# State-space layer with gated output, then rotary attention, on one core

A Trainium2 kernel in Tile, and a series of changes to it. Each change is traced through the code, then its result is given.

The kernel normalises 256 rows of 1024, runs a diagonal complex state-space layer in chunks of `T = 4` steps, gates it with a GLU, and passes the result to an attention layer. `Program` records every engine call on stand-in tiles, orders the calls, and emits them so that a real tile is made when its name is first used. Matmuls and transposes go to the PSUM tiles `acc`, `uz` and `wide`, two buffers each; ACT and DVE copy them out, GPSIMD does powers, memsets and some elementwise work, and SP carries most loads. SBUF names such as "Y", "yT" and "zz" are reused by tiles of different phases, so a later tile takes the slot after the accesses of the earlier one. Other order comes from data dependencies and the semaphores generated for them.

## The inputs

The reference program's inputs, by name, type and shape:

~~~text
x: float32 [1, 256, 1024]
norm_g: float32 [2, 1024]
ssm_w_in: float32 [1, 1024, 2048]
ssm_a_re: float32 [1, 64, 64]
ssm_a_im: float32 [1, 64, 64]
ssm_log_dt: float32 [1, 64]
ssm_b_re: float32 [1, 64, 64, 16]
ssm_b_im: float32 [1, 64, 64, 16]
ssm_c_re: float32 [1, 64, 16, 64]
ssm_c_im: float32 [1, 64, 16, 64]
ssm_d: float32 [1, 1024]
ssm_w_glu: float32 [1, 1024, 1024]
ssm_b_glu: float32 [1, 1024]
ssm_w_out: float32 [1, 1024, 1024]
attn_w_in: float32 [1, 1024, 4096]
attn_q_gain: float32 [1, 128]
attn_k_gain: float32 [1, 128]
attn_w_out: float32 [1, 1024, 1024]
~~~

## The kernel

This version passes the check below. Parts that the changes do not touch are left out, as marked.

~~~python
import math
from contextlib import ExitStack, contextmanager
import numpy as np
import concourse.bass as bass
import concourse.tile as tile
from concourse import mybir
from concourse._compat import with_exitstack
import concourse._compat as _compat
def _warn_once_fixed(msg, *args, **kwargs):
    pass
_compat.warn_once_per_call_stack = _warn_once_fixed
_compat.log.warn_once_per_call_stack = _warn_once_fixed
F = mybir.dt.float32
FR = mybir.dt.float32r
I32 = mybir.dt.int32
AF = mybir.ActivationFunctionType
OP = mybir.AluOpType
ADD, SUB, MUL, MAX, MIN = OP.add, OP.subtract, OP.mult, OP.max, OP.min
D = 1024
S = 256
NG, NC, NP = 64, 16, 64
T = 4
M = S // T
H = 8
HD = 128
ROT = 32
EPS = 1e-6
MAGIC = 12582912.0
TWO_PI = float(np.float32(6.2831845))
C_ID, C_PM, C_K, C_RE, C_M, C_RU, C_I16, C_PD, C_CS, C_MK = 0, 128, 192, 196, 198, 262, 518, 534, 598, 726
C_N = 854
# ... lines 32 to 58 left out
class Program:
    MARK = {"PE": 0, "DVE": 1, "ACT": 2, "POOL": 3, "SP": 4}
    ISSUE = {"SP": 620, "ACT": 650, "POOL": 1050}
    def __init__(self, sbuf, psum, paper):
        self.sbuf, self.psum, self.paper = sbuf, psum, paper
        self.ops, self.seen = [], {}
        self.turn, self.sizes, self.stand, self.last, self.prev, self.users, self.got = {}, {}, {}, {}, {}, {}, {}
        self.open, self.gone, self.log = None, set(), []
    def tile(self, shape, dt=F, name=None, bufs=1, psum=False):
# ... lines 68 to 73 left out
        t = self.paper.dram_tensor(f"{slot}_as_{k}", (128, size), dt).ap()
# ... lines 75 to 83 left out
    def real(self, x):
        if not hasattr(x, "tensor") or x.tensor.name not in self.stand:
            return x
        name = x.tensor.name
        if name not in self.got:
            slot, dt, size, psum = self.stand[name]
            self.got[name] = (self.psum if psum else self.sbuf).tile([128, size], dt, name=slot)
        t = self.got[name]
        y = bass.AP(tensor=t.tensor, offset=x.offset, ap=[list(d) for d in x.ap])
        return y if y.dtype == x.dtype else y.bitcast(x.dtype)
    def engine(self, handle, name):
        prog = self
        class Handle:
            def __getattr__(self, method):
                return lambda *a, **k: prog.add(handle, name, method, a, k)
        return Handle()
    @staticmethod
    def region(x):
        row = int(np.prod(x.tensor.shape[1:]))
        p, f = divmod(int(x.offset), row)
        idx = np.zeros(1, np.int64) + f
        for step, n in list(x.ap)[1:]:
            if step:
                idx = (idx[:, None] + step * np.arange(n)[None, :]).ravel()
        bits = np.zeros(row, np.uint8)
        bits[idx] = 1
        return x.tensor.name, p, p + x.ap[0][1], int.from_bytes(np.packbits(bits).tobytes(), "big")
# ... lines 111 to 197 left out
    def fixed(self):
        self.chain = {}
        yield
        self.chain = None
    @contextmanager
    def group(self):
        self.grouping, self.open = True, None
        yield
        self.grouping, self.open = False, None
    def lag(self, a, b, kind):
        if kind < 0:
            return None
        if a.nbytes:
            return 1800 if a.nbytes > 500000 else 1000
        if a.eng == b.eng:
            return SAME[a.eng] if kind else 0
        return LAG.get((a.eng, b.eng), 70)
# ... lines 215 to 299 left out
    def emit(self):
        for o in self.order():
            for handle, method, a, k in o.calls:
                getattr(handle, method)(*map(self.real, a), **{q: self.real(v) for q, v in k.items()})
RATE = 270
TICK, BUSY = 10240 / 3, 3600
SAME = {"PE": 0, "DVE": 127, "ACT": 140, "POOL": 95, "SP": 0}
LAG = {("ACT", "PE"): 250, ("ACT", "POOL"): 170, ("DVE", "ACT"): 128, ("DVE", "PE"): 230, ("DVE", "POOL"): 155,
       ("PE", "ACT"): 196, ("PE", "DVE"): 196}
ROUNDS = 6
NUDGES = ()
WARM = 12
ROT_B = (0, 1, 2, 3)
ROT_A, ROT_I, ROT_G = (1, 2, 3), (1, 2, 3), ()
LATE = 3
NX, NP_, NZ, NT, NS = 3, 4, 3, 2, 3
TURNS = 3
NQ = 2
N2 = 2
EV = ()
EV_G = ()
YZ_G = True
YL_G = ()
ADD_G = ()
PB_G = ()
HALVES = False
GLU_K = (0, 2, 1, 3, 4, 6, 5, 7)
@with_exitstack
def body(ctx: ExitStack, tc: tile.TileContext, x, norm_g, w_in1, a_re, a_im, log_dt, b_re, b_im,
# ... lines 329 to 331 left out
    prog = Program(ctx.enter_context(tc.tile_pool(name="sb", bufs=1)),
                   ctx.enter_context(tc.tile_pool(name="psum", bufs=1, space=bass.MemoryType.PSUM)),
                   type(nc)("TRN2", target_bir_lowering=False, num_devices=1))
    V, A, G = prog.engine(nc.vector, "DVE"), prog.engine(nc.scalar, "ACT"), prog.engine(nc.gpsimd, "POOL")
    PE, SP = prog.engine(nc.tensor, "PE"), prog.engine(nc.sync, "SP")
    tile_ = prog.tile
    def ap(t, off, dims):
        return bass.AP(tensor=t.tensor, offset=t.offset + off, ap=[list(d) for d in dims])
    def tt(e, o, a, b, op):
        e.tensor_tensor(out=o, in0=a, in1=b, op=op)
    def stt(e, o, a, s, b, op0, op1):
        e.scalar_tensor_tensor(o, a, s, b, op0=op0, op1=op1)
    def ts(e, o, a, s1, s2=None, op0=MUL, op1=None):
        if op1 is None:
            e.tensor_scalar(o, a, s1, None, op0=op0)
        else:
            e.tensor_scalar(o, a, s1, s2, op0=op0, op1=op1)
    def act(o, i, f=AF.Copy, **k):
        A.activation(o, i, f, **k)
    def bc(a, shape):
        return a.to_broadcast(shape)
    def acc():
        return tile_([128, 512], F, name="acc", bufs=2, psum=True)
    def uz():
        return tile_([128, 512], F, name="uz", bufs=2, psum=True)
    def wide():
        return tile_([128, 1024], F, name="wide", bufs=2, psum=True)
    plan = []
    raw, whl = {}, {}
    def plan_rows(w, width, col0, k):
        plan.append(ap(w, k * 128 * width + col0, [[width, 128], [1, 1024]]))
    def plan_n(w, width, col0):
        plan.append(ap(w, col0, [[width, 128], [128 * width, 8], [1, 128]]))
    def plan_cols(w, width, col0, k):
        plan.append(ap(w, 2 * k * 128 * width + col0, [[width, 128], [128 * width, 2], [1, 512]]))
# ... lines 367 to 382 left out
    AHEAD = 4
    def raw_tile(i):
        if i < 16:
            return tile_([128, 1024], F, name=("zh", "zl")[i % 2], bufs=NZ)
        return tile_([128, 1024], F, name="wr", bufs=AHEAD)
    def load_to(n):
        while state["load"] < min(n, len(plan)):
            i = state["load"]
            state["load"] += 1
            raw[i] = raw_tile(i)
            src = plan[i]
            dst = raw[i]
            if len(src.ap) == 3:
                dst = dst.rearrange("p (k n) -> p k n", k=src.ap[1][1])
            SP.dma_start(dst, src)
    def split_part(i, c0, c1):
        if i not in whl:
            load_to(i + 1)
            own = i % 2
            whl[i] = (tile_([128, 1024], FR, name="zh" if own else "X", bufs=NZ if own else NX),
                      tile_([128, 1024], FR, name="zl" if own else "xp", bufs=NZ if own else NP_))
        hi, lo = (w[:, c0:c1] for w in whl[i])
        act(hi, raw[i][:, c0:c1])
        tt(V, lo, raw[i][:, c0:c1], hi.bitcast(F), SUB)
    def split_to(n):
        while state["split"] < min(n, len(plan)):
            i = state["split"]
            state["split"] += 1
            split_part(i, 0, 1024)
            load_to(i + AHEAD)
    def mm3(o, lt, rt, start, stop):
        (lh, ll), (rh, rl) = lt, rt
        with prog.group():
            PE.matmul(o, lh, rh, start=start, stop=False)
            PE.matmul(o, lh, rl, start=False, stop=False)
            PE.matmul(o, ll, rh, start=False, stop=stop)
    _n = [0]
    def tmp(n, bufs=1):
        return tile_([128, 1024], F, name=n, bufs=bufs)
    def small(shape, dt=F):
        _n[0] += 1
        return tile_(shape, dt, name=f"s{_n[0]}")
# ... lines 425 to 428 left out
    V.memset(mhalf, -0.5)
    pw0 = acc()
    with prog.group():
        for q in range(WARM):
            PE.matmul(pw0[:, 0:128], warm, warm, start=True, stop=True)
    nat = tile_([128, 5120], F, name="Y")
    bn, cn = nat[:64, 0:2048], nat[:64, 2048:4096]
    an, ldn = nat[:64, 4096:4224], nat[:32, 4224:4226]
    vn, vb = nat[:16, 4256:4384], nat[32:40, 4256:4384]
    cst = tile_([128, C_N], F, name="cst")
    x8 = tile_([128, 2, D], F, name="zz")
    def x_load(q, i, c0, c1):
        q.dma_start(x8[:, i, c0:c1], ap(x, i * 128 * D + c0, [[D, 128], [1, c1 - c0]]))
    with prog.fixed():
        G.dma_start(vn, ap(norm_g, 0, [[128, 16], [1, 128]]))
        G.dma_start(vb, ap(b_glu, 0, [[128, 8], [1, 128]]))
    with prog.fixed():
        x_load(SP, 0, 0, 256)
        A.dma_start(cst[:, :C_K], consts[:, :C_K])
# ... lines 448 to 460 left out
        for r, w in enumerate((b_re, b_im)):
            SP.dma_start(bn[32 * r:32 * r + 32], ap(w, 0, [[2048, 32], [1, 2048]]))
        load_to(4)
        x_load(SP, 0, 512, 1024)
# ... lines 465 to 467 left out
        for r, w in enumerate((c_re, c_im)):
            for j2 in range(2):
                SP.dma_start(cn[32 * r:32 * r + 32].rearrange("q (c j p) -> q c j p", c=16, j=2)[:, :, j2],
                             ap(w, 1024 * j2, [[2048, 32], [64, 16], [1, 64]]))
        SP.dma_start(cst[:, C_RU:], consts[:, C_RU:])
    dsk = small([64, 64])
    G.memset(dsk, 0.0)
    G.dma_start(dsk[:, 48:64], ap(d_skip, 0, [[16, 64], [1, 16]]))
    ident = cst[:, C_ID:C_ID + 128]
    perm = cst[:64, C_PM:C_PM + 64]
    def side(x):
        return slice(64 * x, 64 * x + 64)
    mask = cst[:, C_MK:C_MK + 128]
    def rstd(ss, n, both=False):
        w = ss.shape[-1]
        ms = small([128, w])
        ts(V, ms, ss, 1.0 / n, EPS, MUL, ADD)
        r = small([128, w])
        G.tensor_tensor(out=r, in0=ms, in1=bc(mhalf, [128, w]), op=OP.pow)
        return (ms, r) if both else r
    pt = acc()
    vec = tile_([128, 24], F, name="vec")
    PE.transpose(pt[:, 256:272], vn, ident[:16, :16])
    V.tensor_copy(vec[:, 0:16], pt[:, 256:272])
    xT = tile_([128, 8, S], F, name="ah")
    def x_turn8(k):
        p = wide()[:, :S]
        with prog.group():
            for i in range(2):
                PE.transpose(p[:, 128 * i:128 * i + 128], x8[:, i, 128 * k:128 * k + 128], ident)
        pm = p.rearrange("p (m s) -> p s m", s=4)
        act(xT[:, k].rearrange("p (s m) -> p s m", s=4), pm, AF.Copy, scale=vec[:, k:k + 1])
    with prog.fixed():
        x_turn8(0)
        x_turn8(1)
    x_turn8(2)
    x_turn8(3)
    bct = tile_([128, 2, 2, 32, 16], F, name="yT")
    bt, ct_ = bct[:, 0], bct[:, 1]
    def b_turn():
        p = wide()
        pv = p.rearrange("p (c x) -> p c x", c=16)
        for c in range(16):
            PE.transpose(pv[:, c], bn[:, c::16], perm)
        act(bt.rearrange("p r q c -> p (r q) c"), pv.rearrange("p c x -> p x c"))
    prog.push = 20000
    b_turn()
    prog.push = 0
    for k in range(4, 8):
        x_turn8(k)
    prog.push = 20000
    PE.transpose(pt[:, 0:64], an, perm)
    for j2 in range(2):
        PE.matmul(pt[side(j2), 64:96], bc(ldn[:, j2:j2 + 1], [32, 64]), perm[:32, :32], start=True, stop=True)
    prog.push = 0
    sa, sb, sx = tmp("t1", 2), tmp("t2", N2), tmp("X", NX)
    def cut(t, o, *dims):
        n = int(np.prod(dims))
        v = t[:, o:o + n]
        if len(dims) == 2:
            return v.rearrange("p (a b) -> p a b", a=dims[0])
        if len(dims) == 3:
            return v.rearrange("p (a b c) -> p a b c", a=dims[0], b=dims[1])
        return v
    lx, n1, n2, r1, r2, p1, dt, th, num, den, dn, iv, nr = (cut(sa, 32 * q, 32) for q in range(13))
    ts(V, lx, pt[:, 64:96], -87.0, 88.0, MAX, MIN)
    L = small([128, 2, 32])
    ts(V, n1, lx, 1.0 / math.log(2.0), MAGIC, MUL, ADD)
    act(L.rearrange("p a b -> p (a b)"), pt[:, 0:64])
    ts(V, n2, n1, MAGIC, op0=SUB)
    ln_hi = 0.693359375
    stt(V, r1, n2, -ln_hi, lx, MUL, ADD)
    stt(V, r2, n2, ln_hi - math.log(2.0), r1, MUL, ADD)
    pw = small([128, 32], I32)
    ts(V, pw, n2, 8388608.0, 127.0 * 8388608.0, MUL, ADD)
    ts(V, p1, r2, 1.0 / 5040.0)
    for f in (720.0, 120.0, 24.0, 6.0, 2.0, 1.0):
        stt(V, p1, p1, 1.0 / f, r2, ADD, MUL)
    stt(V, dt, p1, 1.0, pw.bitcast(F), ADD, MUL)
    LD = cut(sa, 832, 2, 32)
    tt(V, LD, L, bc(dt[:, None, :], [128, 2, 32]), MUL)
    act(th, LD[:, 0], AF.Tanh, scale=0.5)
    tau = small([128, 32])
    ts(V, tau, LD[:, 1], 1.0 / (2.0 * math.pi))
    an2 = cut(sb, 0, 2, 4, 32)
    kv = cst[:, C_K:C_K + 4]
    tt(V, an2[:, 1], bc(tau[:, None, :], [128, 4, 32]), bc(kv[:, :, None], [128, 4, 32]), MUL)
    ts(V, an2[:, 0], an2[:, 1], 0.25, op0=ADD)
    ar = cut(sx, 0, 2, 4, 32)
    ts(V, ar, an2, MAGIC, MAGIC, ADD, SUB)
    tt(V, an2, an2, ar, SUB)
    act(ar, an2, AF.Sin, scale=TWO_PI)
    angles = len(prog.ops) - 1
    ts(V, den, th, -1.0, 1.0, MUL, ADD)
    V.reciprocal(num, den)
    mg = small([128, 4, 32])
    stt(V, mg[:, 3], th, 1.0, num, ADD, MUL)
    tt(V, mg[:, 2], mg[:, 3], mg[:, 3], MUL)
    tt(V, mg[:, 0:2], mg[:, 2:4], bc(mg[:, 2:3], [128, 2, 32]), MUL)
    apw = small([128, 2, 4, 32])
    tt(V, apw, ar, bc(mg[:, None], [128, 2, 4, 32]), MUL)
    sq = cut(sx, 512, 2, 32)
    tt(V, sq, L, L, MUL)
    tt(V, dn, sq[:, 0], sq[:, 1], ADD)
    V.reciprocal(iv, dn)
    ts(V, nr, apw[:, 0, 3], -1.0, op0=ADD)
    t1s, t2s = cut(sx, 640, 2, 32), cut(sx, 768, 2, 32)
    tt(V, t1s, L, bc(nr[:, None, :], [128, 2, 32]), MUL)
    tt(V, t2s, L, bc(apw[:, 1, 3:4], [128, 2, 32]), MUL)
    fu = cut(sx, 896, 2, 32)
    tt(V, fu[:, 0], t1s[:, 0], t2s[:, 1], ADD)
    tt(V, fu[:, 1], t2s[:, 0], t1s[:, 1], SUB)
    ax = small([128, 2, 4, 32])
    tt(V, ax[:, :, 3], fu, bc(iv[:, None, :], [128, 2, 32]), MUL)
    m1, m2 = cut(sb, 512, 2, 3, 32), cut(sx, 0, 2, 3, 32)
    for ri, m in ((0, m1), (1, m2)):
        tt(V, m, apw[:, :, 1:4], bc(ax[:, ri, 3][:, None, None, :], [128, 2, 3, 32]), MUL)
    tt(V, ax[:, 0, 0:3], m1[:, 0], m2[:, 1], SUB)
    tt(V, ax[:, 1, 0:3], m1[:, 1], m2[:, 0], ADD)
    ss1 = small([128, 2])
    junk = tmp("t2", N2)
    for i in range(2):
        A.activation(junk, x8[:, i], AF.Square, accum_out=ss1[:, i:i + 1])
        prog.ops[-1].deps[angles] = -1
    rs1 = rstd(ss1, D)
    pv0 = wide()
    PE.transpose(pv0[:, 0:8], vb, ident[32:40, 32:40])
    V.tensor_copy(vec[:, 16:24], pv0[:, 0:8])
    rse = small([128, 2, 2])
    tt(V, rse, bc(rs1[:, :, None], [128, 2, 2]), bc(cst[:, C_RE:C_RE + 2][:, None, :], [128, 2, 2]), MUL)
    for i in range(2):
        PE.matmul(pv0[:, 8:10], cst[:, C_RU + 128 * i:C_RU + 128 * i + 128], rse[:, i], start=(i == 0), stop=(i == 1))
    rum = small([128, 2])
    V.tensor_copy(rum, pv0[:, 8:10])
    def c_turn():
        p = wide()
        pv = p.rearrange("p (c r q) -> p c r q", c=16, r=2)
        for c in range(16):
            PE.transpose(p[:, 64 * c:64 * c + 64], cn[:, 128 * c:128 * c + 128], perm)
        for r in range(2):
            act(ct_[:, r], pv[:, :, r].rearrange("p c q -> p q c"), AF.Copy, scale=1.0 - 2.0 * r)
    XT = {}
    X = {}
    def products(b, out, pw_, w, signs):
        q8 = slice(8 * b, 8 * b + 8)
        sh = [128, 8, 4, 16]
        t = tmp("tb", NT).rearrange("p (r q s c) -> p r q s c", r=2, q=8, s=4)
        aw = lambda ri: bc(pw_[:, ri, :, q8].rearrange("p s q -> p q s")[:, :, :, None], sh)
        wv = lambda r: bc(w[:, r, q8][:, :, None, :], sh)
        for r in range(2):
            tt(V, out[:, r], aw(0), wv(r), MUL)
            tt(V, t[:, r], aw(1), wv(1 - r), MUL)
            tt(V, out[:, r], out[:, r], t[:, r], signs[r])
    def x_table(b):
        X[b] = tmp("X", NX)
        products(b, X[b].rearrange("p (r q s c) -> p r q s c", r=2, q=8, s=4), ax, bt, (SUB, ADD))
    def x_turn(b):
        XT[b] = tile_([128, 8, 128], F, name="xp", bufs=NP_)
        p = wide()
        for h in range(2):
            for q in range(4):
                o = 512 * h + 128 * q
                PE.transpose(p[:, o:o + 128], X[b][:, o:o + 128], ident)
        act(XT[b].rearrange("p a b -> p (a b)"), p)
    UA = {}
    def u_step(k):
        if k == 0:
            UA[0], UA[1] = [uz(), uz()], [acc(), acc()]
        load_to(k + 6)
        for hf in range(2):
            for e in range(2):
                PE.matmul(UA[hf][e], xT[:, k, 128 * e:128 * e + 128], raw[k][:, 512 * hf:512 * hf + 512],
                          start=(k == 0), stop=(k == 7))
    U = tile_([128, 16, 128], F, name="U2")
    swap = []
    def u_turn(hf):
        um = tile_([128, 16, 4, 16], F, name="um")
        if not swap:
            swap.append(tile_([128, 2, 1024], F, name="zz"))
        far, near = swap[0][:, 0], swap[0][:, 1]
        for e in range(2):
            act(far[:, 512 * e:512 * e + 512].rearrange("p (j q c) -> p j q c", j=2, c=16),
                UA[hf][e].rearrange("p (q j c) -> p j q c", j=2, c=16), AF.Copy, scale=rum[:, e:e + 1])
        for q in range(2):
            for f in range(2):
                SP.dma_start(near.rearrange("p (e q x) -> p q e x", e=2, q=2)[64 * f:64 * f + 64, q],
                             far.rearrange("p (e f x) -> p f e x", e=2, f=2)[64 * q:64 * q + 64, f])
        swap.append(len(prog.ops) - 1)
        prog.behind = prog.behind or swap[-1]
        for a in range(2):
            act(um[:, a::2], near.rearrange("p (s a j c) -> p a j s c", s=4, a=2, c=16)[:, a])
        for b in range(2):
            p = (uz, acc)[hf]()
            for q in range(4):
                j = 8 * b + 2 * q
                PE.transpose(p[:, 128 * q:128 * q + 128], um[:, j:j + 2].rearrange("p j s c -> p (j s c)"), ident)
            jp = 8 * hf + 4 * b
            act(U[:, jp:jp + 4].rearrange("p a b -> p (a b)"), p)
    turns = {}
    a4 = mg[:, 0]
    quarter = small([128, 1])
    G.memset(quarter, TWO_PI / 4)
    t4 = small([128, 32])
    def turned(t, b):
        return t[:, 8 * b:8 * b + 8].rearrange("p (h a) -> p a h", a=2)
    def rotations(q):
        sh = [128, 8, M]
        mv = cst[:, C_M:C_M + M]
        EC, ES = turns[q] = [tile_(sh, F, name=n, bufs=TURNS) for n in ("EC", "ES")]
        if q in ROT_A:
            for j in range(8):
                act(ES[:, j], mv, AF.Copy, scale=t4[:, 8 * q + j % 4 * 2 + j // 4:8 * q + j % 4 * 2 + j // 4 + 1])
        else:
            tt(G, ES.rearrange("p (a h) m -> p a h m", a=2), bc(turned(t4, q)[:, :, :, None], [128, 2, 4, M]),
               bc(mv[:, None, None, :], [128, 2, 4, M]), MUL)
        turn = tile_(sh, F, name="ys", bufs=2)
        if q in ROT_I:
            act(turn, ES, AF.Copy, bias=MAGIC)
            if q in ROT_G:
                act(turn, turn, AF.Copy, bias=-MAGIC)
                tt(G, ES, turn, ES, SUB)
            else:
                stt(V, ES, turn, MAGIC, ES, SUB, SUB)
        else:
            ts(V, turn, ES, MAGIC, MAGIC, ADD, SUB)
            tt(G if q in ROT_G else V, ES, turn, ES, SUB)
        if q in ROT_B:
            act(EC, ES, AF.Abs)
        else:
            ts(V, EC, ES, 0.0, op0=OP.abs_max)
        act(EC, EC, AF.Sin, scale=-TWO_PI, bias=quarter)
        act(ES, ES, AF.Sin, scale=-TWO_PI)
    act(t4, tau, AF.Copy, scale=4.0)
    def y_table(b):
        products(b, Y[:, :, 8 * b:8 * b + 8, ::-1], apw, ct_, (ADD, SUB))
    def k_table(b):
        p = wide()
        xv = X[b].rearrange("p (r q x) -> p r q x", r=2, q=8)
        with prog.group():
            for r in range(2):
                for a in range(2):
                    for hh in range(4):
                        for j2 in range(2):
                            o = 512 * j2 + 16 * hh
                            PE.matmul(p[side(a), o:o + 16], xv[side(j2), r, 2 * hh + a], ct_[side(j2), r, 8 * b + 2 * hh + a],
                                      start=(r == 0 and hh == 0), stop=(r == 1), skip_group_check=True)
        kv = lambda t: t[:, 8 * b:8 * b + 8].rearrange("p (h j) c -> p h j c", j=2)
        tt(V, kv(KS), p.rearrange("p (j x) -> p j x", j=2)[:, :, 0:64].rearrange("p j (h c) -> p h j c", c=16), kv(dm), ADD)
    def w_table():
        kv = KS.rearrange("p j c -> p (j c)")
        act(W[:, :, 48:64], KS)
        for t in (2, 1, 0):
            ps = [acc(), acc()]
            with prog.group():
                for a in range(2):
                    rows, o = side(a), C_ID + 64 * a + 16 * (3 - t)
                    PE.matmul(ps[a][rows], cst[rows, o:o + 64], kv[rows], start=True, stop=True)
            for a in range(2):
                rows = side(a)
                act(W[rows, :, 16 * t:16 * t + 16], ps[a][rows].rearrange("p (j c) -> p j c", c=16))
    vts = {}
    def ssm_in(b):
        p = wide()
        for ri in range(2):
            for hh in range(4):
                for j2 in range(2):
                    with prog.group():
                        for a in range(2):
                            o = 512 * a + (4 * ri + hh) * 64
                            PE.matmul(p[side(j2), o:o + 64], XT[b][side(a), 4 * ri + hh, side(j2)],
                                      U[side(a), 4 * b + hh, side(j2)], start=True, stop=True)
        vts[b] = p
    PSTS = {}
    def rotate(b):
        ec, es = (t.rearrange("p a b -> p (a b)") for t in turns[b])
        dz = tile_([128, 8, M], F, name="D0", bufs=2)
        act(dz.rearrange("p (a h) m -> p a h m", a=2), bc(turned(a4, b)[:, :, :, None], [128, 2, 4, M]))
        A.activation(dz[:, :, 0:1], dz[:, :, 0:1], AF.Copy, scale=0.0)
        d0 = dz.rearrange("p a b -> p (a b)")
        sh = [128, 2, 2, 256]
        v = lambda t: t.rearrange("p (r x) -> p r x", r=2)
        w = lambda t: t.rearrange("p (r a x) -> p r a x", r=2, a=2)
        q = vts[b].rearrange("p (a r x) -> p r a x", a=2, r=2)
        turn = lambda e: bc(e.rearrange("p (a x) -> p a x", a=2)[:, None], sh)
        t1, t2 = tmp("t1", 2), tmp("t2", N2)
        tt(V, w(t1), q, turn(ec), MUL)
        tt(V, w(t2), q[:, ::-1], turn(es), MUL)
        tt(V, v(t1)[:, 0], v(t1)[:, 0], v(t2)[:, 0], ADD)
        tt(V, v(t1)[:, 1], v(t1)[:, 1], v(t2)[:, 1], SUB)
        for ri in range(2):
            V.tensor_tensor_scan(v(t2)[:, ri], d0, v(t1)[:, ri], 0.0, op0=MUL, op1=ADD)
        return t2
    PSTS = {}
    def states(b, t2, p):
        ec, es = (t[:, :, :M - 1] for t in turns[b])
        pa, pc = tmp("tb", NT), tmp("t3", NQ)
        gm = lambda t: t.rearrange("p (r g m) -> p r g m", r=2, m=M)
        first = lambda t: t.rearrange("p (g m) -> p g m", m=M)[:, :, 0]
        G.memset(first(pc), 0.0)
        ts(V, first(pa), p[1][:, 0:16], 0.0, 0.0, MIN, MAX)
        z = gm(t2)[:, :, :, :M - 1]
        tt(V, gm(pa)[:, :, :, 1:], z, bc(ec[:, None], [128, 2, 8, M - 1]), MUL)
        stt(V, gm(pc)[:, 0, :, 1:], z[:, 1], -1.0, es, MUL, MUL)
        tt(V, gm(pc)[:, 1, :, 1:], z[:, 0], es, MUL)
        PSTS[b] = pa, pc
    yT = None
    def place(b, a):
        return 4 * (b // 2) + 2 * a + b % 2
    def product(p, h, a, j2, lt, rt, start, stop):
        PE.matmul(p[j2][side(a), 64 * h:64 * h + 64], lt, rt, start=start, stop=stop, skip_group_check=True)
    def ssm_within(b):
        if b % 2:
            p = wide().rearrange("p (j x) -> p j x", j=2)
            p = p[:, 0], p[:, 1]
        else:
            p = acc(), acc()
        with prog.group():
            for h in range(4):
                for j2 in range(2):
                    for a in range(2):
                        product(p, h, a, j2, U[side(a), 4 * b + h, side(j2)], W[side(a), 8 * b + 2 * h + j2], h == 0, False)
        return p
    def ssm_out(b, p):
        for i, t in enumerate(PSTS[b]):
            tv = t.rearrange("p (r a h m) -> p r a h m", r=2, a=2, h=4)
            with prog.group():
                for r in range(2):
                    for h in range(4):
                        for a in range(2):
                            for j2 in range(2):
                                product(p, h, a, j2, tv[side(j2), r, a, h],
                                        Y[side(j2), r, 8 * b + 2 * h + a].rearrange("p k c -> p (k c)"), False, i == 1 and r == 1)
        ys = tile_([128, 4, 8, 16], F, name="ys", bufs=2)
        for j2 in range(2):
            act(ys[:, :, j2::2], p[j2][:, 0:256].rearrange("p (j t c) -> p t j c", j=4, t=4))
        q = uz()
        for t in range(4):
            PE.transpose(q[:, 128 * t:128 * t + 128], ys[:, t].rearrange("p j c -> p (j c)"), ident)
        for f in range(2):
            n = place(b, f)
            act(yT[:, n].rearrange("p (m t) -> p t m", t=4),
                q.rearrange("p (t f m) -> p t f m", t=4, f=2)[:, :, f], AF.Gelu_apprx_tanh)
    zs = []
    def z_pair(m):
        if not zs:
            zs.append(tile_([128, 8, S], F, name="zz"))
        zz = zs[0]
        p = uz()
        for n in (2 * m, 2 * m + 1):
            load_to(min(8 + n + 4, 16))
            for k in range(8):
                PE.matmul(p[:, S * (n % 2):S * (n % 2) + S], raw[8 + n][:, 128 * k:128 * k + 128], xn[:, k],
                          start=(k == 0), stop=(k == 7))
        act(zz[:, 2 * m:2 * m + 2].rearrange("p a (m s) -> p a s m", s=4), p.rearrange("p (a s m) -> p a s m", a=2, s=4), AF.Silu)
    pr = wide()
    for i in range(2):
        PE.transpose(pr[:, 128 * i:128 * i + 128], bc(rs1[:, i:i + 1], [128, 128]), ident)
    rrow = tile_([128, S], F, name="rrow")
    act(rrow.rearrange("p (s m) -> p s m", s=4), pr[:, :S].rearrange("p (m s) -> p s m", s=4))
    xn = tile_([128, 8, S], F, name="al")
    for k in range(0, 8, 4):
        tt(V, xn[:, k:k + 4], xT[:, k:k + 4], bc(rrow[:, None, :], [128, 4, S]), MUL)
    for k in range(8):
        u_step(k)
    prog.push = 10000
    c_turn()
    prog.push = 0
    u_turn(0)
    u_turn(1)
    yd = tile_([128, 5120], F, name="Y")
    Y = cut(yd, 0, 2, 32, 64).rearrange("p r q (k c) -> p r q k c", k=4)
    KS, dm = cut(yd, 4096, 32, 16), cut(yd, 4608, 32, 16)
    pd = wide()
    for a in range(2):
        PE.matmul(pd[side(a), 0:32], dsk, cst[:64, C_PD + 32 * a:C_PD + 32 * a + 32], start=True, stop=True)
    dk = small([128, 32])
    act(dk, pd[:, 0:32])
    tt(G, dm, bc(dk[:, :, None], [128, 32, 16]), bc(cst[:, C_I16:C_I16 + 16][:, None, :], [128, 32, 16]), MUL)
    for b in range(4):
        x_table(b)
        x_turn(b)
        k_table(b)
    for b in range(2):
        ssm_in(b)
    for b in range(4):
        y_table(b)
    W = tile_([128, 32, 64], F, name="BW")
    w_table()
    for b in range(3):
        rotations(b)
    yT = tile_([128, 8, S], F, name="yT")
    ps = {0: ssm_within(0)}
    states(0, rotate(0), ps[0])
    for m in range(4):
        z_pair(m)
    rotations(3)
    ssm_in(2)
# ... lines 865 to 875 left out
    states(3, z3, ps[3])
    prog.behind = swap[-1]
    zz = zs[0]
    ssm_out(2, ps[2])
# ... lines 880 to 882 left out
    for b in range(4):
        for n in (place(b, 0), place(b, 1)):
            act(yh[:, n], yT[:, n])
            tt(G if b in YL_G else V, yl[:, n], yT[:, n], yh[:, n].bitcast(F), SUB)
    for n in range(8):
        if YZ_G:
            tt(V, yT[:, n], yT[:, n], zz[:, n], MUL)
        else:
            stt(V, yT[:, n], yT[:, n], 0.5, zz[:, n], MUL, MUL)
    late = tile_([128, 5120], F, name="Y")
    h1 = late[:, 2048:4096].rearrange("p (i d) -> p i d", i=2)
# ... lines 894 to 896 left out
    hb = tile_([128, 8], F, name="hb")
    ts(V, hb, vec[:, 16:24], 0.5)
    def glu_tile(n):
        p = (uz, wide)[n % 2]()
        split_to(16 + n + 2)
        hi, lo = whl[16 + n]
        for k in GLU_K:
            o = slice(128 * k, 128 * k + 128)
            mm3(p[:, :S], (hi[:, o], lo[:, o]), (yh[:, k], yl[:, k]), k == GLU_K[0], k == GLU_K[-1])
        tg = tile_([128, S], F, name="st", bufs=NS)
        act(tg, p[:, :S], AF.Tanh, scale=0.5, bias=hb[:, n:n + 1])
        split_gated(n, tg, 1.0, yT[:, n], ADD, 0.5 if YZ_G else 1.0)
    def split_gated(n, a, s, b, op0, w=1.0):
        gt = tile_([128, 512], F, name="D0", bufs=2)[:, :S]
# ... lines 911 to 918 left out
        else:
            act(gh, gt, AF.Copy, scale=w)
            stt(V, gl, gt, w, gh.bitcast(F), MUL, SUB)
        gts[n] = (gh, gl)
    def out_step(n, base, acc_, c, i, c0, c1):
        hi, lo = whl[base + n]
        gh, gl = gts[n]
        t, cs = slice(128 * i, 128 * i + 128), slice(512 * c + c0, 512 * c + c1)
        mm3(acc_, (gh[:, t], gl[:, t]), (hi[:, cs], lo[:, cs]), n == 0, n == 7)
    def out_product(base, halves):
        parts = [(acc(), 0, 0, 0, 512), (acc(), 0, 1, 0, 512), (uz(), 1, 0, 0, 512)]
        if halves:
            parts += [(uz()[:, 0:256], 1, 1, 0, 256), (wide()[:, 0:256], 1, 1, 256, 512)]
        else:
            parts += [(uz(), 1, 1, 0, 512)]
# ... lines 934 to 945 left out
    jk = tmp("t2", N2)[:, :512]
    hh = tile_([128, 8, S], FR, name="ah")
    hl = tile_([128, 8, S], FR, name="al")
    for j, (oa, c, i, lo, hi) in enumerate(out_product(24, HALVES)):
# ... lines 950 to 952 left out
        if i:
            for n in range(4 * c + lo // 128, 4 * c + hi // 128):
                if n % 2 == 0:
                    p2 = wide()
                p = p2[:, S * (n % 2):S * (n % 2) + S]
                with prog.group():
                    for j in range(2):
                        PE.transpose(p[:, 128 * j:128 * j + 128], h1[:, j, 128 * n:128 * n + 128], ident)
                if n % 2:
                    for m in (n - 1, n):
                        g, p = vec[:, 8 + m:9 + m], p2[:, S * (m % 2):S * (m % 2) + S]
                        act(hh[:, m], p, AF.Copy, scale=g)
                        stt(V, hl[:, m], p, g, hh[:, m].bitcast(F), MUL, SUB)
    ssum = tile_([128, 2], F, name="ssum")
    tt(V, ssum, ss2[:, 0:2], ss2[:, 2:4], ADD)
# ... lines 968 to 970 left out
    em = tile_([128, 2], F, name="em")
    ts(V, em, ms2, EPS)
    qkg = tile_([128, 2, 32], F, name="qkg")
    gcol = tile_([128, 2], F, name="gcol")
# ... lines 975 to 987 left out
    QT = tile_([128, H, 128], F, name="yT")
    KT = tile_([128, H, 128], F, name="zz")
    VV = tmp("tb", NT)
    def chunk(ci, base):
        ps = [(acc, uz)[ci % 2]() for _ in range(2)]
        for k in range(8):
            if k % 2 == 0:
                split_to(base + k // 2 + 2)
            hi, lo = whl[base + k // 2]
            cs = slice((k % 2) * 512, (k % 2) * 512 + 512)
            for i in range(2):
                t = slice(128 * i, 128 * i + 128)
                mm3(ps[i], (hh[:, k, t], hl[:, k, t]), (hi[:, cs], lo[:, cs]), k == 0, k == 7)
        return ps
    QP, KP, VP = {}, {}, {}
    def pair(shape, *names, bufs=1):
        return [tile_(shape, FR, name=n, bufs=bufs) for n in names]
    def parts(hl, x, p, g):
        hi, lo = (t[x] for t in hl)
        act(hi, p, AF.Copy, scale=g)
        stt(V, lo, p, g, hi.bitcast(F), MUL, SUB)
    def qk_chunk(ps, r, half, dst):
        if r:
            KP[half] = pair([128, 4, S], *(("U2", "BW"), ("um", "t3"))[half])
        else:
            QP[half] = pair([128, 4, 128], "EC", "ES", bufs=TURNS)
        for i in range(2):
            pv = ps[i].rearrange("p (h d) -> p h d", h=4)
            s2 = tile_([128, 4, HD], F, name="ys", bufs=2)
            act(s2, pv, AF.Square)
            s4 = small_t([128, 4])
            V.tensor_reduce(s4, s2, axis=mybir.AxisListType.X, op=ADD)
            ms = small_t([128, 4])
            ts(V, ms, s4, 1.0 / HD, em[:, i:i + 1], MUL, ADD)
            rr = small_t([128, 4])
            G.tensor_tensor(out=rr, in0=ms, in1=bc(mhalf, [128, 4]), op=OP.pow)
            n = tile_([128, 4, HD], F, name="D0", bufs=2)
            tt(V, n, pv, bc(rr[:, :, None], [128, 4, HD]), MUL)
            sh = [128, 4, 32]
            ra, rb = small_t(sh), small_t(sh)
            tt(V, ra, n[:, :, 0:32], bc(rt[:, r, i, 0][:, None, :], sh), MUL)
            sh2 = [128, 4, 2, 16]
            for a in range(2):
                tt(V, rb[:, :, 16 * a:16 * a + 16], n[:, :, 16 - 16 * a:32 - 16 * a],
                   bc(rt[:, r, i, 1, 16 * a:16 * a + 16][:, None, :], [128, 4, 16]), MUL)
            tt(V, n[:, :, 0:32], ra, rb, ADD)
            p = wide()
# ... lines 1035 to 1044 left out
    def small_t(shape):
        _m[0] += 1
        return tile_(shape, F, name="sm" + "_".join(map(str, shape[1:])), bufs=4)
    OT = late[:, :2048].rearrange("p (h s) -> p h s", h=H)
# ... lines 1049 to 1116 left out
_INS = ["x", "norm_g", "ssm_w_in", "ssm_a_re", "ssm_a_im", "ssm_log_dt", "ssm_b_re", "ssm_b_im",
        "ssm_c_re", "ssm_c_im", "ssm_d", "ssm_w_glu", "ssm_b_glu", "ssm_w_out",
        "attn_w_in", "attn_q_gain", "attn_k_gain", "attn_w_out"]
def kernel(**inputs):
# ... lines 1121 to 1124 left out
    for name in _INS:
        a = np.ascontiguousarray(inputs[name])
        arrays[f"in_{name}_dram"] = a
        args.append(nc.dram_tensor(f"in_{name}_dram", a.shape, mybir.dt.from_np(a.dtype), kind="ExternalInput").ap())
    c = constants()
    arrays["consts_dram"] = c
    args.append(nc.dram_tensor("consts_dram", c.shape, F, kind="ExternalInput").ap())
    args.append(nc.dram_tensor("out_0_dram", (1, S, D), F, kind="ExternalOutput").ap())
# ... lines 1133 to 1137 left out
~~~

## The check

Each version is built for the chip and then run in the instruction-level simulator with its race detector on. The run must end, and the outputs must be finite and agree with the reference within bounds. A version can fail by a data race (a PSUM bank conflict among them), a semaphore race, a deadlock, NaN or inf, wrong values, a read of memory that it has not written, or a refusal by the build. The simulator fills memory that was never written with NaN and refuses most reads of bytes that still belong to an earlier tile. Tile gives a tile its slot at its first write; tiles of one tag take their slots in the order in which the code first writes them, while other ready work may be reordered; a deadlock over slots is found when the kernel is built.

## Change 1, to the kernel above

~~~diff
--- before.py
+++ after.py
@@ -500,20 +500,7 @@
     with prog.fixed():
         x_turn8(0)
         x_turn8(1)
-    x_turn8(2)
-    x_turn8(3)
-    bct = tile_([128, 2, 2, 32, 16], F, name="yT")
-    bt, ct_ = bct[:, 0], bct[:, 1]
-    def b_turn():
-        p = wide()
-        pv = p.rearrange("p (c x) -> p c x", c=16)
-        for c in range(16):
-            PE.transpose(pv[:, c], bn[:, c::16], perm)
-        act(bt.rearrange("p r q c -> p (r q) c"), pv.rearrange("p c x -> p x c"))
-    prog.push = 20000
-    b_turn()
-    prog.push = 0
-    for k in range(4, 8):
+    for k in range(2, 8):
         x_turn8(k)
     prog.push = 20000
     PE.transpose(pt[:, 0:64], an, perm)
@@ -599,6 +586,14 @@
         PE.matmul(pv0[:, 8:10], cst[:, C_RU + 128 * i:C_RU + 128 * i + 128], rse[:, i], start=(i == 0), stop=(i == 1))
     rum = small([128, 2])
     V.tensor_copy(rum, pv0[:, 8:10])
+    bct = tile_([128, 2, 2, 32, 16], F, name="yT")
+    bt, ct_ = bct[:, 0], bct[:, 1]
+    def b_turn():
+        p = wide()
+        pv = p.rearrange("p (c x) -> p c x", c=16)
+        for c in range(16):
+            PE.transpose(pv[:, c], bn[:, c::16], perm)
+        act(bt.rearrange("p r q c -> p (r q) c"), pv.rearrange("p c x -> p x c"))
     def c_turn():
         p = wide()
         pv = p.rearrange("p (c r q) -> p c r q", c=16, r=2)
@@ -623,12 +618,12 @@
         products(b, X[b].rearrange("p (r q s c) -> p r q s c", r=2, q=8, s=4), ax, bt, (SUB, ADD))
     def x_turn(b):
         XT[b] = tile_([128, 8, 128], F, name="xp", bufs=NP_)
-        p = wide()
         for h in range(2):
+            p = acc()
             for q in range(4):
                 o = 512 * h + 128 * q
-                PE.transpose(p[:, o:o + 128], X[b][:, o:o + 128], ident)
-        act(XT[b].rearrange("p a b -> p (a b)"), p)
+                PE.transpose(p[:, 128 * q:128 * q + 128], X[b][:, o:o + 128], ident)
+            act(XT[b][:, 4 * h:4 * h + 4].rearrange("p a b -> p (a b)"), p)
     UA = {}
     def u_step(k):
         if k == 0:
@@ -764,7 +759,7 @@
         gm = lambda t: t.rearrange("p (r g m) -> p r g m", r=2, m=M)
         first = lambda t: t.rearrange("p (g m) -> p g m", m=M)[:, :, 0]
         G.memset(first(pc), 0.0)
-        ts(V, first(pa), p[1][:, 0:16], 0.0, 0.0, MIN, MAX)
+        ts(V, first(pa), p[0][:, 0:16], 0.0, 0.0, MIN, MAX)
         z = gm(t2)[:, :, :, :M - 1]
         tt(V, gm(pa)[:, :, :, 1:], z, bc(ec[:, None], [128, 2, 8, M - 1]), MUL)
         stt(V, gm(pc)[:, 0, :, 1:], z[:, 1], -1.0, es, MUL, MUL)
@@ -819,6 +814,7 @@
                 PE.matmul(p[:, S * (n % 2):S * (n % 2) + S], raw[8 + n][:, 128 * k:128 * k + 128], xn[:, k],
                           start=(k == 0), stop=(k == 7))
         act(zz[:, 2 * m:2 * m + 2].rearrange("p a (m s) -> p a s m", s=4), p.rearrange("p (a s m) -> p a s m", a=2, s=4), AF.Silu)
+    b_turn()
     pr = wide()
     for i in range(2):
         PE.transpose(pr[:, 128 * i:128 * i + 128], bc(rs1[:, i:i + 1], [128, 128]), ident)
@@ -829,9 +825,7 @@
         tt(V, xn[:, k:k + 4], xT[:, k:k + 4], bc(rrow[:, None, :], [128, 4, S]), MUL)
     for k in range(8):
         u_step(k)
-    prog.push = 10000
     c_turn()
-    prog.push = 0
     u_turn(0)
     u_turn(1)
     yd = tile_([128, 5120], F, name="Y")
@@ -845,8 +839,8 @@
     tt(G, dm, bc(dk[:, :, None], [128, 32, 16]), bc(cst[:, C_I16:C_I16 + 16][:, None, :], [128, 32, 16]), MUL)
     for b in range(4):
         x_table(b)
+        k_table(b)
         x_turn(b)
-        k_table(b)
     for b in range(2):
         ssm_in(b)
     for b in range(4):
~~~

The change moves `b_turn` and its tile `bct` from before the last `x_turn8` calls to after `rum`, with the call just before `pr`, turns `X[b]` through two `acc` tiles, calls `k_table` before `x_turn`, drops the push around `c_turn`, and makes `states` read `p[0]`. Two things are to be checked: whether `bn` stays intact in `nat` until `b_turn` has read it, and whether `p[0][:, 0:16]` is written and finite for every `b`.

`bn` is columns 0 to 2047 of `nat`, the tile named "Y" with one buffer. The next "Y" tile, `yd`, is allocated after `u_turn(1)`, while `b_turn()` now stands before `pr`. Its sixteen transposes are therefore among the accesses `yd` waits for, and `bn` stays intact.

In `ssm_within` the products with `h == 0` write columns 0 to 63 of `p[0]` for both `side(a)`, so `p[0][:, 0:16]` is written and finite, and `ts` turns it into 0. That read also orders PE: `ssm_out` waits for `pa`, and `pa` waits for the bank that `ts` reads. At `h = 3` the group writes `p[0]` first and `p[1]` last, so for `b = 0` the last two products, into the other `acc` tile, are outside this chain.

The second product of `ssm_out` (`r = h = a = 0`, `j2 = 1`) writes `p[1][side(0)]` from stationary rows 64 to 127. The late `ssm_within` product writes `p[1][side(0)]` from rows 0 to 63. The Trainium skill's page "PSUM — Partial Sum Buffer" leaves ordering two row tiles on one bank to software; here they race.

Verdict: it fails with a data race.

Result: the version failed with a data race.

~~~text
PsumBankConflict: PSUM bank conflict (core 0): PE WRITE(acc_1_909) and the earlier PE WRITE(acc_1_909) both use PSUM bank 1, partitions 0-31, and nothing orders them: the earlier instruction is PE instruction #436 and engine PE is only synchronized with PE instructions through #435. PSUM collision: two Tensor Engine matmuls from different row tiles (stationary operands at SBUF partitions 0 and 64, tiling mode 64x64) write the same PSUM bank quadrant (partitions 0-63 and 0-63) without ordering. The PE array runs different row tiles of one tiling mode concurrently; on trn2 this is NRT error 1004 (PSUM_COLLISION) at 4 or more fp32 columns per matmul and silently wrong sums at 1-2 columns. Order the two with a semaphore wait, or put them on different banks. (neuron-cc's scheduler fences such pairs, in a pass concourse does not run; Tile serializes the accesses to each PSUM bank.)
[cut]
~~~

## Change 2, to the kernel above

~~~diff
--- before.py
+++ after.py
@@ -623,12 +623,12 @@
         products(b, X[b].rearrange("p (r q s c) -> p r q s c", r=2, q=8, s=4), ax, bt, (SUB, ADD))
     def x_turn(b):
         XT[b] = tile_([128, 8, 128], F, name="xp", bufs=NP_)
-        p = wide()
         for h in range(2):
+            p = acc()
             for q in range(4):
                 o = 512 * h + 128 * q
-                PE.transpose(p[:, o:o + 128], X[b][:, o:o + 128], ident)
-        act(XT[b].rearrange("p a b -> p (a b)"), p)
+                PE.transpose(p[:, 128 * q:128 * q + 128], X[b][:, o:o + 128], ident)
+            act(XT[b][:, 4 * h:4 * h + 4].rearrange("p a b -> p (a b)"), p)
     UA = {}
     def u_step(k):
         if k == 0:
~~~

The change makes `x_turn` transpose `X[b]` in two halves, each into its own `acc` tile with its own copy, instead of into one `wide` tile with a single copy. Two things are to be checked: whether the two copies together fill `XT[b]` in the layout that `ssm_in` reads, and whether each `acc` slot is released by its earlier user, `UA[1]` included, before `x_turn` writes it.

`X[b]` has 1024 columns, 512 for each `r`. In half `h` the four transposes read the blocks at `512 * h + 128 * q` and fill columns `128 * q` of one `acc` tile, 512 fp32 columns or one bank. The copy puts them in `XT[b][:, 4 * h:4 * h + 4]`, so block `4 * h + q` of `X[b]` lands in block `4 * h + q` of `XT[b]`. Two halves write all eight blocks, and `ssm_in` reads block `4 * ri + hh`, with `ri` in the place of `h` and `hh` in that of `q`.

`acc` has `bufs=2`, so each tile waits for the one two before it. In code order come the two tiles of `UA[1]`, two in `u_turn(1)`, then eight here. `UA[1][e]` is last read by the `act` into `far`, ahead of the transposes of `u_turn(1)`; those tiles are read by the `act` into `U`, ahead of `x_turn(0)`. Each later half waits for the same half of the previous `b` to be copied into `XT`, which has `NP_` = 4 slots for four values of `b`. No reader needs a later `acc` tile, so no circle forms.

Verdict: it passes the check.

Result: the version passed the check.

## Change 3, on top of change 2

~~~diff
--- before.py
+++ after.py
@@ -599,6 +599,14 @@
         PE.matmul(pv0[:, 8:10], cst[:, C_RU + 128 * i:C_RU + 128 * i + 128], rse[:, i], start=(i == 0), stop=(i == 1))
     rum = small([128, 2])
     V.tensor_copy(rum, pv0[:, 8:10])
+    bct = tile_([128, 2, 2, 32, 16], F, name="yT")
+    bt, ct_ = bct[:, 0], bct[:, 1]
+    def b_turn():
+        p = wide()
+        pv = p.rearrange("p (c x) -> p c x", c=16)
+        for c in range(16):
+            PE.transpose(pv[:, c], bn[:, c::16], perm)
+        act(bt.rearrange("p r q c -> p (r q) c"), pv.rearrange("p c x -> p x c"))
     def c_turn():
         p = wide()
         pv = p.rearrange("p (c r q) -> p c r q", c=16, r=2)
@@ -819,6 +827,7 @@
                 PE.matmul(p[:, S * (n % 2):S * (n % 2) + S], raw[8 + n][:, 128 * k:128 * k + 128], xn[:, k],
                           start=(k == 0), stop=(k == 7))
         act(zz[:, 2 * m:2 * m + 2].rearrange("p a (m s) -> p a s m", s=4), p.rearrange("p (a s m) -> p a s m", a=2, s=4), AF.Silu)
+    b_turn()
     pr = wide()
     for i in range(2):
         PE.transpose(pr[:, 128 * i:128 * i + 128], bc(rs1[:, i:i + 1], [128, 128]), ident)
@@ -829,9 +838,7 @@
         tt(V, xn[:, k:k + 4], xT[:, k:k + 4], bc(rrow[:, None, :], [128, 4, S]), MUL)
     for k in range(8):
         u_step(k)
-    prog.push = 10000
     c_turn()
-    prog.push = 0
     u_turn(0)
     u_turn(1)
     yd = tile_([128, 5120], F, name="Y")
@@ -845,8 +852,8 @@
     tt(G, dm, bc(dk[:, :, None], [128, 32, 16]), bc(cst[:, C_I16:C_I16 + 16][:, None, :], [128, 32, 16]), MUL)
     for b in range(4):
         x_table(b)
+        k_table(b)
         x_turn(b)
-        k_table(b)
     for b in range(2):
         ssm_in(b)
     for b in range(4):
~~~

The change keeps the early `b_turn` call, allocates a second `bct` under `yT`, calls a redefined `b_turn` into it before `pr`, drops the push around `c_turn`, and calls `k_table` before `x_turn`. Two things are to be checked: whether the first `bct`, which has no reader, gives up the `yT` slot, and whether `bn` still holds its data in `nat` when the second `b_turn` reads it.

The first `bct` is accessed once, by the ACT copy in the early `b_turn()`. A tile's release waits for its accesses and needs no reader, so "yT" is free when that copy is done. The second tile is first written later in the code, by the second `b_turn()`. The names `bt` and `ct_` are rebound by then: that copy fills `bt`, 64 × 16 = 1024 columns, and the two copies of `c_turn` fill `ct_`, 512 columns each. `x_table`, `k_table` and `y_table` read these writes, with or without the push.

`bn` is columns 0 to 2047 of `nat`, the one-buffer "Y" tile; both calls only read it. The next "Y" tile is `yd`, allocated after `u_turn(1)`, so its first write waits for the second call's sixteen transposes as well as those of `c_turn`. `bn` is intact at both reads.

The swapped `k_table` and `x_turn` both only read `X[b]`. One writes a `wide` tile and `KS`, the other `acc` tiles and `XT[b]`, so neither needs the other's result.

Verdict: it passes the check.

Result: the version passed the check.

## Change 4, to the kernel above

~~~diff
--- before.py
+++ after.py
@@ -599,6 +599,14 @@
         PE.matmul(pv0[:, 8:10], cst[:, C_RU + 128 * i:C_RU + 128 * i + 128], rse[:, i], start=(i == 0), stop=(i == 1))
     rum = small([128, 2])
     V.tensor_copy(rum, pv0[:, 8:10])
+    bct = tile_([128, 2, 2, 32, 16], F, name="yT")
+    bt, ct_ = bct[:, 0], bct[:, 1]
+    def b_turn():
+        p = wide()
+        pv = p.rearrange("p (c x) -> p c x", c=16)
+        for c in range(16):
+            PE.transpose(pv[:, c], bn[:, c::16], perm)
+        act(bt.rearrange("p r q c -> p (r q) c"), pv.rearrange("p c x -> p x c"))
     def c_turn():
         p = wide()
         pv = p.rearrange("p (c r q) -> p c r q", c=16, r=2)
~~~

The change adds, after `rum`, a second allocation of `bct` under `yT`, rebinds `bt` and `ct_` to it, and defines `b_turn` again, leaving the existing `b_turn()` call where it was. Two things are to be checked: whether the `bt` that `x_table` reads has been written in the tile it then names, and whether the `yT` slot passes from the first `bct` to the second in order.

`b_turn()` is called once, before `x_turn8(4)`, when `bt` still names the first `bct`; its `act(bt.rearrange(...` writes that tile. After `rum`, `bt` and `ct_` name a second tile, and the redefined `b_turn` is never called. Every line from this allocation to `x_table(0)` is printed, and the writes into the second tile are the two in `c_turn`, `act(ct_[:, r], ...)`, which cover columns 1024 to 2047. Its `bt`, columns 0 to 1023, is written by nothing. `x_table` looks up `bt` when it is called, so `wv` in `products` reads those columns of the second tile.

"yT" has one buffer. The first tile has no reader and is done after its copy, so the second can take the slot at `c_turn`'s write, in order. The hand-over moves no ownership of bytes that the new tile does not write: those under `bt` still belong to the first tile, and the simulator refuses the read. On a chip both tiles share shape and offset, so the bytes would be those of the old copy; what is missing is a write of this `bt` for the read to follow.

Verdict: it reads memory that it has not written, or goes out of bounds.

Result: the version read memory that it had not written, or went out of bounds.

~~~text
RuntimeError: Attempt to read data for sbuf tensor yT_0_262 (id: 43) accessed memory that's potentially conflicting with
  - yT_0_232 (line 90, id: 36)
~~~

## Change 5, on top of change 3

~~~diff
--- before.py
+++ after.py
@@ -631,12 +631,12 @@
         products(b, X[b].rearrange("p (r q s c) -> p r q s c", r=2, q=8, s=4), ax, bt, (SUB, ADD))
     def x_turn(b):
         XT[b] = tile_([128, 8, 128], F, name="xp", bufs=NP_)
+        p = wide()
         for h in range(2):
-            p = acc()
             for q in range(4):
                 o = 512 * h + 128 * q
-                PE.transpose(p[:, 128 * q:128 * q + 128], X[b][:, o:o + 128], ident)
-            act(XT[b][:, 4 * h:4 * h + 4].rearrange("p a b -> p (a b)"), p)
+                PE.transpose(p[:, o:o + 128], X[b][:, o:o + 128], ident)
+        act(XT[b].rearrange("p a b -> p (a b)"), p)
     UA = {}
     def u_step(k):
         if k == 0:
@@ -852,8 +852,8 @@
     tt(G, dm, bc(dk[:, :, None], [128, 32, 16]), bc(cst[:, C_I16:C_I16 + 16][:, None, :], [128, 32, 16]), MUL)
     for b in range(4):
         x_table(b)
+        x_turn(b)
         k_table(b)
-        x_turn(b)
     for b in range(2):
         ssm_in(b)
     for b in range(4):
~~~

The change returns `x_turn` to one `wide` tile with a single copy into `XT[b]` and calls `x_turn` before `k_table` again, keeping both `b_turn` calls and both `bct` tiles. Two things are to be checked: whether the two `wide` slots pass among `x_turn`, `k_table` and `ssm_in` without a circular wait, and whether the second `bct` is fully written before `x_table` and `k_table` read it.

`wide` has `bufs=2`, so each tile waits for the one two before it. From `pd` on, the code takes them as `x_turn(b)`, `k_table(b)` for four values of `b`, then `ssm_in(0)` and `ssm_in(1)`. An `x_turn` tile is freed by the `act` into `XT[b]`, whose name "xp" has four slots for four tiles. A `k_table` tile is freed by the `tt` into `KS`, which needs `dm` and the matmuls of `X[b]` with `ct_`. `ssm_in(0)` waits for the copy of `x_turn(3)`, and `ssm_in(1)` for the `tt` of `k_table(3)`. None of these readers needs a later `wide` tile, so the waits all point backwards.

The second `bct` has 2 × 2 × 32 × 16 = 2048 columns. The second `b_turn()` copies 64 × 16 = 1024 of them into `bt` on 128 partitions, from a `bn` that `yd` cannot replace before those transposes are done. `c_turn` copies 512 into each `ct_[:, r]`. Both calls stand before the loop, so `x_table` reads a written `bt` and `k_table` a written `ct_`, each ordered by its data dependency.

Verdict: it passes the check.

Result: the version passed the check.

## Change 6, to the kernel above

~~~diff
--- before.py
+++ after.py
@@ -676,10 +676,9 @@
         EC, ES = turns[q] = [tile_(sh, F, name=n, bufs=TURNS) for n in ("EC", "ES")]
         if q in ROT_A:
             for j in range(8):
-                act(ES[:, j], mv, AF.Copy, scale=t4[:, 8 * q + j % 4 * 2 + j // 4:8 * q + j % 4 * 2 + j // 4 + 1])
+                act(ES[:, j], mv, AF.Copy, scale=t4[:, 8 * q + j:8 * q + j + 1])
         else:
-            tt(G, ES.rearrange("p (a h) m -> p a h m", a=2), bc(turned(t4, q)[:, :, :, None], [128, 2, 4, M]),
-               bc(mv[:, None, None, :], [128, 2, 4, M]), MUL)
+            tt(G, ES, bc(t4[:, 8 * q:8 * q + 8][:, :, None], sh), bc(mv[:, None, :], sh), MUL)
         turn = tile_(sh, F, name="ys", bufs=2)
         if q in ROT_I:
             act(turn, ES, AF.Copy, bias=MAGIC)
@@ -700,6 +699,8 @@
     act(t4, tau, AF.Copy, scale=4.0)
     def y_table(b):
         products(b, Y[:, :, 8 * b:8 * b + 8, ::-1], apw, ct_, (ADD, SUB))
+    def side(x):
+        return slice(64 * x, 64 * x + 64)
     def k_table(b):
         p = wide()
         xv = X[b].rearrange("p (r q x) -> p r q x", r=2, q=8)
@@ -733,8 +734,9 @@
                 for j2 in range(2):
                     with prog.group():
                         for a in range(2):
-                            o = 512 * a + (4 * ri + hh) * 64
-                            PE.matmul(p[side(j2), o:o + 64], XT[b][side(a), 4 * ri + hh, side(j2)],
+                            r = (ri + a) % 2
+                            o = 512 * r + (2 * hh + a) * 64
+                            PE.matmul(p[side(j2), o:o + 64], XT[b][side(a), 4 * r + hh, side(j2)],
                                       U[side(a), 4 * b + hh, side(j2)], start=True, stop=True)
         vts[b] = p
     PSTS = {}
~~~

The change indexes `t4` in natural order in `rotations`, makes `ssm_in` write its output by `r` and then by `2 * hh + a`, and defines `side` a second time. Two things are to be checked: whether the two matmuls of each `ssm_in` group, on different `side(a)` rows, write different PSUM banks, and whether `rotate` and `ssm_out` read the element order that `ssm_in` and `rotations` produce.

In one `ssm_in` group `r = (ri + a) % 2`, so `a = 0` and `a = 1` get different `r`, and `512 * r` puts the two matmuls in different banks. The pairing changes with `ri`, however. At `ri = 0`, bank 1 of the `wide` tile is written by `a = 1`, stationary rows 64 to 127; at `ri = 1` it is written by `a = 0`, rows 0 to 63. The group `ri = 0, hh = 3, j2 = 0` ends at column 512 + 7 * 64 = 960 on `side(0)`. Three matmuls later `ri = 1, hh = 0, j2 = 0, a = 0` writes column 512 on `side(0)`: the same bank and quadrants from another row tile. Both read finished `XT[b]` and `U`, so no data edge separates them. The Trainium skill's page "TensorE: Matmul & The Clock Gate" lets such tiles run concurrently, and they collide.

The element order is a second fault. `rotate` still splits `vts[b]` as `"p (a r x) -> p r a x"`, while the tile now holds `r` outermost and `2 * hh + a` inside. It would give wrong values, but the race stops the run inside `ssm_in`, before `rotate` reads that tile.

Verdict: it fails with a data race.

Result: the version failed with a data race.

~~~text
PsumBankConflict: PSUM bank conflict (core 0): PE WRITE(wide_1_657) and the earlier PE WRITE(wide_1_657) both use PSUM bank 5, partitions 0-31, and nothing orders them: the earlier instruction is PE instruction #266 and engine PE is only synchronized with PE instructions through #212. PSUM collision: two Tensor Engine matmuls from different row tiles (stationary operands at SBUF partitions 64 and 0, tiling mode 64x64) write the same PSUM bank quadrant (partitions 0-63 and 0-63) without ordering. The PE array runs different row tiles of one tiling mode concurrently; on trn2 this is NRT error 1004 (PSUM_COLLISION) at 4 or more fp32 columns per matmul and silently wrong sums at 1-2 columns. Order the two with a semaphore wait, or put them on different banks. (neuron-cc's scheduler fences such pairs, in a pass concourse does not run; Tile serializes the accesses to each PSUM bank.)
[cut]
~~~
